# A change to a kernel

A Trainium2 kernel in Tile. Each change is traced through the code before it is run; then its result is given, and at the end why.

## The inputs

From the reference program:

~~~python
D_MODEL = 1024
BATCH = 1
SEQ = 1024
DEPTH = 1
GRID_W = 64
HEAD_DIM = 64
D_MIX = D_MODEL
C_WIDTH = D_MIX // 4
A_WIDTH = ((D_MIX - C_WIDTH) // 2 // HEAD_DIM) * HEAD_DIM
B_WIDTH = D_MIX - C_WIDTH - A_WIDTH
A_HEADS = A_WIDTH // HEAD_DIM
B_HEADS = B_WIDTH // HEAD_DIM
NA_KH = 8
NA_KW = 16
POOL_WINDOWS = (2, 4, 8, 16)
N_POOL_GROUPS = 4
POOL_CH = C_WIDTH // N_POOL_GROUPS
R_W = 32
R_A = 32
R_G = 64
DECAY_SCALE = math.exp(-0.5)
GN_EPS = 64e-5
IN_WIDTH = 3 * A_WIDTH + 3 * B_WIDTH + R_W + R_A + R_G + C_WIDTH
N_GROUPS = 4
EXPERTS_PER_GROUP = 8
N_EXPERTS = N_GROUPS * EXPERTS_PER_GROUP
TOP_K = 2
D_EXPERT = 512
MOE_BLOCK = 128
ALPHA = (2 * DEPTH) ** 0.25
BETA = (8 * DEPTH) ** -0.25
LN_EPS = 1e-5
NEG_INF = -1e30
kernel_name = "hybrid_natten_rwkv7_pool_hmoe_encoder"
~~~

The reference program's inputs, by name, type and shape:

~~~text
x: float32 [1, 1024, 1024]
c: float32 [1, 1024]
w_mod: float32 [1, 1024, 6144]
b_mod: float32 [1, 6144]
w_in: float32 [1, 1024, 2688]
na_rpb: float32 [1, 6, 15, 31]
rw_conv: float32 [1, 3, 1152]
rw_w0: float32 [1, 2, 384]
rw_w_up: float32 [1, 2, 32, 384]
rw_a0: float32 [1, 2, 384]
rw_a_up: float32 [1, 2, 32, 384]
rw_g_up: float32 [1, 64, 384]
rw_k_k: float32 [1, 384]
rw_k_a: float32 [1, 384]
rw_r_k: float32 [1, 6, 64]
rw_gn_gain: float32 [1, 384]
rw_gn_bias: float32 [1, 384]
pool_w: float32 [1, 4, 64, 64]
pool_scale: float32 [1, 256]
w_out: float32 [1, 1024, 1024]
ln1_gain: float32 [1, 1024]
ln1_bias: float32 [1, 1024]
ln2_gain: float32 [1, 1024]
ln2_bias: float32 [1, 1024]
moe_w_group: float32 [1, 1024, 4]
moe_b_group: float32 [1, 4]
moe_w_expert: float32 [1, 1024, 32]
moe_b_expert: float32 [1, 32]
moe_w_gate: float32 [1, 32, 1024, 512]
moe_w_up: float32 [1, 32, 1024, 512]
moe_w_down: float32 [1, 32, 512, 1024]
~~~

## The kernel

This version passes the check below. Parts that the changes do not touch are left out, as marked.

~~~python
import itertools
import math
from contextlib import ExitStack, nullcontext
import numpy as np
import concourse.bass as bass
import concourse.tile as tile
from concourse import mybir
F32 = mybir.dt.float32
F32R = mybir.dt.float32r
I32 = mybir.dt.int32
AF = mybir.ActivationFunctionType
OP = mybir.AluOpType
AX = mybir.AxisListType
PSUM = bass.MemoryType.PSUM
DRAM = bass.MemoryType.DRAM
D = 1024
S = 1024
NH = 384
# ... lines 19 to 21 left out
ALPHA = 2.0 ** 0.25
LN_EPS = 1e-5
GN_EPS = 64e-5
NB, NPRE, NX, NY, NP = 3, 3, 4, 3, 50
NEG = -1e30
_CONST_COLS = {}
def _consts():
    blocks = []
    pos = 0
    def add(name, a):
        nonlocal pos
        a = np.asarray(a, np.float32)
        assert a.shape[0] == 128
        _CONST_COLS[name] = (pos, a.shape[1])
        blocks.append(a)
        pos += a.shape[1]
# ... lines 38 to 68 left out
    cs = np.clip(q - 8, 0, 48)
    add("colmask", np.where((kc >= cs) & (kc < cs + 16), 0.0, NEG))
    t = np.arange(S)
    ed = np.zeros((128, 2, 16), np.float32)
    iv = np.zeros((128, 2), np.float32)
    for g, win in enumerate((2, 4, 8, 16)):
        lo = np.clip(t - win // 2, 0, S - 1)
        hi = np.clip(t + win // 2 - 1, 0, S - 1)
        rc = (1.0 / (hi - lo + 1)).astype(np.float32)
        rows = slice(64 * (g % 2), 64 * (g % 2) + 64)
        ed[rows, g // 2, :8] = rc[:8]
        ed[rows, g // 2, 8:] = rc[-8:]
        iv[rows, g // 2] = 1.0 / win
    add("pedge", ed.reshape(128, 32))
    add("pinv", iv)
    add("iota128", np.broadcast_to(np.arange(128), (128, 128)))
# ... lines 85 to 91 stand in the diff
    add("m3", np.broadcast_to((128 * np.arange(8)[:, None] + np.array([0, 32, 64])).reshape(1, 24), (128, 24)))
    add("before", np.broadcast_to(2 * np.arange(1, 16) + (3 - NPRE), (128, 15)))
    return np.ascontiguousarray(np.concatenate(blocks, axis=1))
XTB, WAT, WMB, UB, WB = 2, (3, 5, 7), 3, 2, 3
NPE, UACT, AHEAD = 2, 1, 2
_CONSTS = _consts()
_NCOL = _CONSTS.shape[1]
# ... lines 99 to 105 stand in the diff
F0, FS, SOLVE, INV, OUT = 17, ((1,), (1,), (1, 0)), 2, 13, 1
W0 = 3
class Builder:
    def __init__(self, nc, I, out):
        self.nc, self.I, self.out = nc, I, out
    def setup(self):
        nc, tc, I = self.nc, self.tc, self.I
        self.cp = self.ctx.enter_context(tc.tile_pool(name="cp", bufs=1))
        self.dram = self.ctx.enter_context(tc.tile_pool(name="dram", bufs=1, space=DRAM))
        cst = self.cst
        nc.sync.dma_start(cst[:, 0:256], I["consts"][:, 0:256])
        self.C = {k: cst[:, a:a + n] for k, (a, n) in _CONST_COLS.items()}
        self.C["iota32"] = self.C["iota128"][:, 0:32]
        eps = self.cp.tile([128, 4], F32, name="eps")
        nc.vector.memset(eps[:, 0:1], LN_EPS)
        nc.vector.memset(eps[:, 1:2], GN_EPS)
        nc.vector.memset(eps[:, 2:3], 0.0)
        self.eps = eps
    def columns(self):
        nc, I = self.nc, self.I
# ... lines 126 to 144 left out
        self.fc = self.cp.tile([128, 2, 3, 16], F32, name="fc")
    def split(self, pool, src, shape, tag, bufs, eng=None):
# ... lines 147 to 170 left out
    def mod_acc(self, pool, c0, n, acc, bufs, eng=None):
        nc, I = self.nc, self.I
# ... lines 173 to 180 left out
    def phase1(self):
        nc, tc, I, C = self.nc, self.tc, self.I, self.C
        ident = C["ident"]
        dt = lambda n, *s: self.dram.tile(list(s), F32, name=n)
        hd = self.hd = dt("hd", 18, 128, S)
        self.wd = dt("wd", 2, 3, 128, 2, 1040)
        self.zrd, self.bkd = dt("zrd", 3, 2, 128, 2048), dt("bkd", 3, 2, 128, 2048)
        self.vtd, self.bgd = dt("vtd", 3, 64, 16, 128), dt("bgd", 3, 128, 2, S)
        pool = lambda n, bufs=1, **k: tc.tile_pool(name=n, bufs=bufs, reuse_waits="tile", **k)
        with ExitStack() as ctx:
# ... lines 191 to 197 left out
            with pool("xs", 2, side="right") as xs:
# ... lines 199 to 204 left out
                bc = xs.tile([128, 2, 8], F32, name="bc", bufs=1)
# ... lines 206 to 227 left out
                pgs = [[ps.tile([128, 512], F32, name="pg", bufs=4) for _ in range(2)] for _ in range(2)]
                pgs.append([ps.tile([128, 512], F32, name="pt", bufs=3) for _ in range(2)])
                m1 = xs.tile([128, 2, 8], F32, name="m1", bufs=1)
                after = got.ins
                def modulate(k):
                    wm = xs.tile([128, 2, 8, 128], F32, name="wm", bufs=WMB)
                    acc = xs.tile([128, 2, 128], F32, name="acc")
# ... lines 235 to 251 left out
                    for i in range(2):
                        x, sh, sc = xnT[i][:, k, :], m1[:, 0, k:k + 1], m1[:, 1, k:k + 1]
# ... lines 254 to 283 left out
            def gemm(c0, evac):
                wh, wl = self.load_w(wp, c0)
                for nh in range(2):
                    pg = ps.tile([128, 512], F32, name="pg", bufs=4)
# ... lines 288 to 290 left out
            def heads(first, hp, part=(1, 0, 2)):
                for i in part:
                    h = st.tile([128, S], F32, name="h")
                    gemm(NH * (first + i) + 128 * hp,
                         lambda nh, ns, pg: nc.scalar.activation(h[:, ns], pg, AF.Copy,
                                                                 scale=0.125 if first + i == 0 else 1.0))
                    nc.sync.dma_start(hd[3 * (first + i) + hp], h)
            with pool("lb", side="right") as lb:
# ... lines 299 to 301 left out
                def done(n, evac, also=None):
# ... lines 303 to 329 left out
    def layer_norm(self, pool, src, dst, act=False):
# ... lines 331 to 343 left out
    def norm_rows(self, pool, src, sums, junk, dst, gain, bias, alone, out_sum):
        nc, n = self.nc, -1.0 / D
        mv = pool.tile([128, 4], F32, name="mv", bufs=6)
        if sums.shape[1] == 2:
            nc.vector.tensor_scalar(mv[:, 0:1], sums[:, 0:1], sums[:, 1:2], n, op0=OP.add, op1=OP.mult)
        else:
            nc.vector.tensor_scalar(mv[:, 0:1], sums, n, None, op0=OP.mult)
        nc.scalar.activation(junk, src, AF.Square, bias=mv[:, 0:1], accum_out=mv[:, 1:2])
        nc.scalar.activation(mv[:, 2:3], mv[:, 1:2], AF.Sqrt, bias=self.eps[:, 0:1], scale=1.0 / D)
        nc.vector.reciprocal(mv[:, 3:4], mv[:, 2:3])
        if alone:
            for h in range(2):
                c = slice(512 * h, 512 * h + 512)
                nc.vector.scalar_tensor_tensor(dst[:, c], src[:, c], mv[:, 0:1], gain[:, c], op0=OP.add, op1=OP.mult)
                nc.vector.scalar_tensor_tensor(dst[:, c], dst[:, c], mv[:, 3:4], bias[:, c], op0=OP.mult, op1=OP.add,
                                               accum_out=out_sum[:, h:h + 1] if out_sum is not None else None)
            return
        nc.vector.tensor_mul(mv[:, 1:2], mv[:, 0:1], mv[:, 3:4])
        nc.scalar.activation(dst, src, AF.Identity, bias=mv[:, 1:2], scale=mv[:, 3:4])
        nc.gpsimd.tensor_mul(dst, dst, gain)
        if out_sum is None:
            nc.vector.tensor_add(dst, dst, bias)
        else:
            nc.vector.scalar_tensor_tensor(dst, dst, 1.0, bias, op0=OP.mult, op1=OP.add, accum_out=out_sum)
    def mod_rest(self, mr, ps):
        nc, C = self.nc, self.C
        for i in range(4):
            for q in range(4):
                c0 = 2048 + 1024 * i + 256 * q
                acc = mr.tile([128, 256], F32, name="acc2")
# ... lines 374 to 383 left out
        nc, C = self.nc, self.C
# ... lines 385 to 409 left out
        for nh in range(2):
# ... lines 411 to 418 left out
        nc, I = self.nc, self.I
# ... lines 420 to 434 left out
    def low_rank(self, lb, nh, pg):
        nc, ns, al = self.nc, slice(512 * nh, 512 * nh + 512), slice(32, 64)
# ... lines 437 to 445 left out
        nc.scalar.activation(t, pg, AF.Tanh, scale=0.5)
# ... lines 447 to 451 left out
    def lora(self, ps, lb):
        nc, C = self.nc, self.C
        for d in range(2):
            sig = lb.tile([128, 8, NH], F32, name="sig")
            for tt in range(8):
                pg = ps.tile([128, NH], F32, name="pg", bufs=4)
# ... lines 458 to 481 left out
    def natten_bias(self):
        nc, tc, I = self.nc, self.tc, self.I
        self.rpbd = self.dram.tile([90, 64, 128], F32, name="rpbd")
        with tc.tile_pool(name="rp", bufs=1) as rp:
# ... lines 486 to 490 left out
    def natten(self, hp, at, ps):
        nc, tc, C = self.nc, self.tc, self.C
        bank = self.bank
        bias = at.tile([128, 15, 64], F32, name="bias")
# ... lines 495 to 508 left out
                nc.tensor.transpose(pt[:, 128 * j:128 * j + 128], vT[:, 128 * c:128 * c + 128], C["ident"])
# ... lines 510 to 546 left out
                        nc.tensor.transpose(pt[:, 128 * j:128 * j + 128], p[:, 128 * (g + j):128 * (g + j) + 128], C["ident"])
# ... lines 548 to 569 left out
        nc, C = self.nc, self.C
# ... lines 571 to 584 left out
        nc.scalar.activation(sq, k, AF.Square, scale=self.kk_c[:, hp:hp + 1])
# ... lines 586 to 597 left out
        for nh in range(2):
# ... lines 599 to 612 left out
                nc.tensor.transpose(pv[:, 128 * j:128 * j + 128], v[:, 128 * tt:128 * tt + 128], C["ident"])
# ... lines 614 to 646 left out
        for nh in range(2):
# ... lines 648 to 661 left out
        nc, C = self.nc, self.C
# ... lines 663 to 684 left out
    def rwkv_solve(self, am, rp, first=False):
        nc, C = self.nc, self.C
# ... lines 687 to 701 left out
        T = rp.tile([128, 32, 32], F32, name="T")
# ... lines 703 to 717 left out
    def rwkv_inverse(self, am, t, rp, tp, ps):
        nc, C = self.nc, self.C
# ... lines 720 to 722 left out
        tt = tp.tile([128, 16, 2, 64], F32, name="tt", bufs=2)
# ... lines 724 to 737 left out
        for g in range(4):
            lo, y1 = self.lo, self.y1
# ... lines 740 to 743 left out
            py = ps.tile([128, 4, 64], F32, name="g")
# ... lines 745 to 758 left out
    def rwkv_scan(self, hp, am, tt, rp, ps, after, yp=None):
        nc, C = self.nc, self.C
# ... lines 761 to 777 left out
                    nc.tensor.transpose(pk[:, j], bk[:, j], C["ident"])
# ... lines 779 to 782 left out
        def direction(d):
# ... lines 784 to 814 left out
            for step in range(16):
# ... lines 816 to 819 left out
                fc = self.fc[:, d, hp, 4 * g + j:4 * g + j + 1]
# ... lines 821 to 869 left out
    def rwkv_out(self, hp, y, rp, ps, to=None):
        nc, C = self.nc, self.C
# ... lines 872 to 887 left out
        for nh in range(2):
            ns = slice(512 * nh, 512 * nh + 512)
# ... lines 890 to 895 left out
                self.gate = nc.tensor.transpose(pt[:, j], y[:, 4 * nh + j], C["ident"]).ins
# ... lines 897 to 904 left out
    def phase3_weights(self, p3, wp, mk):
        nc, I = self.nc, self.I
# ... lines 907 to 912 left out
        self.rows = p3.tile([128, 3, D], F32, name="rows")
# ... lines 914 to 922 left out
    def phase3(self, p3, wo, mk, ps):
        nc, tc, I, C = self.nc, self.tc, self.I, self.C
        rows = self.rows
        with ExitStack() as ctx:
            def first(x, **k):
                p = ctx.enter_context(tc.tile_pool(name=f"w{x}", bufs=1, reuse_waits="tile", **k))
# ... lines 929 to 933 left out
            wk = ctx.enter_context(tc.tile_pool(name="wk", bufs=2, reuse_waits="tile"))
# ... lines 935 to 937 left out
            def load(tt):
                ts = slice(128 * tt, 128 * tt + 128)
# ... lines 940 to 949 left out
            def project(tt):
# ... lines 951 to 961 left out
                sm = wk.tile([128, 4], F32, name="sm", bufs=4)
                for nh in range(2):
                    ns = slice(512 * nh, 512 * nh + 512)
                    pg = ps.tile([128, 512], F32, name="pg")
# ... lines 966 to 970 left out
                    nc.vector.scalar_tensor_tensor(t[:, ns], t[:, ns], ALPHA, pg, op0=OP.mult, op1=OP.add,
                                                   accum_out=sm[:, nh:nh + 1])
# ... lines 973 to 976 left out
            def norms(tt, x1, sm, cum):
                ts = slice(128 * tt, 128 * tt + 128)
# ... lines 979 to 989 left out
                        nc.tensor.transpose(pt[:, j], u[:, 128 * k:128 * k + 128], C["ident"])
                    nc.scalar.copy(uT[kh], pt)
                pl = ps.tile([128, 36], F32, name="pg" if tt >= PLG else "pl")
# ... lines 993 to 995 left out
            done = []
# ... lines 997 to 1006 left out
    def expert_parts(self, x, w, parts):
        for i in parts:
            src = self.I[("moe_w_gate", "moe_w_up", "moe_w_down")[i]][0, x]
            yield w[i], src.rearrange("(p k) n -> p k n", k=8) if i < 2 else src.rearrange("(j p) n -> p j n", p=128)
    def expert_load(self, x, w, parts):
        for dst, src in self.expert_parts(x, w, parts):
            self.nc.sync.dma_start(dst, src)
    def route_tile(self, tt, pl, cum, wk, ps):
        nc, C = self.nc, self.C
        V = nc.vector
        ix, pos, mx, ge = (self.rs[n] for n in ("ix", "pos", "mx", "ge"))
# ... lines 1018 to 1020 left out
        def first_max(src, n, m, i):
# ... lines 1022 to 1024 left out
            V.tensor_tensor_reduce(out=c, in0=c, in1=iota[:, 0:n], scale=1.0, scalar=1e30, op0=OP.add, op1=OP.min,
                                   accum_out=i)
# ... lines 1027 to 1030 left out
        pen = tile(4, "pen")
# ... lines 1032 to 1058 left out
        for j in range(2):
            c = tile(32, "c32")
            V.tensor_tensor_reduce(out=c, in0=pc[:, 0:32], in1=oh[j], scale=1.0, scalar=0.0, op0=OP.mult, op1=OP.add,
                                   accum_out=pos[:, j, tt:tt + 1])
# ... lines 1063 to 1070 left out
    def router(self, tc):
        nc, I = self.nc, self.I
        self.rtc = tc
        with ExitStack() as ctx:
            p = ctx.enter_context(tc.tile_pool(name="rt", bufs=1))
            ps = ctx.enter_context(tc.tile_pool(name="psr", bufs=2, space=PSUM))
            self.expert_load(2, (self.wg[2], self.wu[2], self.wd[2]), range(3))
            self.route(p, ps)
    def route(self, p, ps):
        nc, C = self.nc, self.C
        n = [0]
        def T(*shape, dt=F32):
            n[0] += 1
            return p.tile([128, *shape], dt, name=f"rt{n[0]}")
        V = nc.vector
        S1 = V.tensor_single_scalar
        bc = lambda a, m: a[:, :, None].to_broadcast([128, a.shape[1], m])
# ... lines 1088 to 1093 stand in the diff
        nbi = T(33, dt=I32)
        V.tensor_copy(nbi, cnt)
        S1(nbi, nbi, 127, op=OP.add)
        S1(nbi, nbi, 7, op=OP.arith_shift_right)
        nA, nV, hot, nB, key = T(33), T(33), T(33), T(33), T(33)
        V.tensor_copy(nA, nbi)
        V.tensor_scalar(hot, cnt, 128.0, None, op0=OP.is_gt)
        V.scalar_tensor_tensor(nA, C["kbase"], 0.0, nA, op0=OP.is_ge, op1=OP.add)
        V.scalar_tensor_tensor(nA, nA, 1.0, hot, op0=OP.subtract, op1=OP.mult)
        V.tensor_sub(nV, nA, hot)
        V.scalar_tensor_tensor(key, cnt, -32.0, C["kbase"], op0=OP.mult, op1=OP.add)
        V.scalar_tensor_tensor(nB, cnt, 0.0, hot, op0=OP.is_gt, op1=OP.subtract)
        V.scalar_tensor_tensor(nB, C["kbase"], NPRE - 0.5, nB, op0=OP.is_gt, op1=OP.mult)
        tot = T(2)
# ... lines 1108 to 1114 left out
        V.tensor_reduce(col(3), w[E], axis=AX.X, op=OP.add)
        V.tensor_scalar(col(5), col(3), 2.0, float(3 - NPRE) + 4096.0, op0=OP.mult, op1=OP.add)
        V.scalar_tensor_tensor(col(5), hot[E, 32:33], -4096.0, col(5), op0=OP.mult, op1=OP.add)
        oh = T(32)
        V.tensor_scalar(oh[E], C["ident"][E, 0:32], col(5), None, op0=OP.mult)
        pz = ps.tile([128, 512], F32, name="pg", bufs=4)
        nc.tensor.matmul(pz[0:32, 96:128], C["ones"][E, 0:32], oh[E], start=True, stop=True)
        di, dj = T(16, dt=I32), T(16, dt=I32)
        row, un = T(16), T(16)
        V.tensor_copy(di, fl(self.rs["pos"]))
        S1(dj, di, 127, op=OP.bitwise_and)
        V.tensor_copy(row, dj)
        ohr, ohs = T(16, 128), T(16, 128, dt=F32R)
        for j in range(16):
            last = nc.gpsimd.tensor_scalar(ohr[:, j], C["iota128"], row[:, j:j + 1], None, op0=OP.is_equal)
            nc.scalar.activation(ohs[:, j], ohr[:, j], AF.Copy, scale=C["orow1"][:, j:j + 1])
        S1(di, di, 7, op=OP.arith_shift_right)
        V.tensor_copy(un, di)
# ... lines 1133 to 1140 stand in the diff
        V.tensor_reduce(col(1), w[E], axis=AX.X, op=OP.add)
        V.tensor_scalar(w[E, 0:15], C["before"][E], col(1), None, op0=OP.is_le)
        V.tensor_reduce(col(2), w[E, 0:15], axis=AX.X, op=OP.add)
        V.scalar_tensor_tensor(col(2), col(2), tot[E, 0:1], col(1), op0=OP.min, op1=OP.add)
        V.tensor_scalar(w[E], pz[E, 96:128], col(1), None, op0=OP.is_le)
        V.tensor_reduce(col(1), w[E], axis=AX.X, op=OP.add)
        V.scalar_tensor_tensor(col(2), col(1), float(NPRE), col(2), op0=OP.add, op1=OP.add)
        V.scalar_tensor_tensor(col(2), col(2), ec(3), ec(2), op0=OP.mult, op1=OP.add)
        V.scalar_tensor_tensor(q[E, 6:7], col(0), 1.0, ec(4), op0=OP.add, op1=OP.subtract)
        V.scalar_tensor_tensor(q[E, 7:8], col(3), 1.0, ec(4), op0=OP.add, op1=OP.subtract)
# ... lines 1151 to 1153 left out
        V.scalar_tensor_tensor(col(4), col(7), 64.0, col(6), op0=OP.mult, op1=OP.add)
        oh = T(32)
        V.tensor_scalar(oh[E], C["ident"][E, 0:32], col(4), None, op0=OP.mult)
        nc.tensor.matmul(pz[:, 64:96], C["ones"][E], oh[E], start=True, stop=True)
        pos, m8 = T(8), T(8)
# ... lines 1159 to 1164 stand in the diff
        pa, mm = T(16), T(16)
        V.tensor_reduce(pa, ohe, axis=AX.X, op=OP.add)
        V.tensor_copy(di, pa)
        S1(dj, di, 63, op=OP.bitwise_and)
        V.tensor_copy(pa, dj)
        S1(di, di, 6, op=OP.arith_shift_right)
# ... lines 1171 to 1175 left out
        blk = T(16, NP, dt=F32R)
        V.tensor_tensor(blk, bc(pa, NP), C["iota128"][:, None, 0:NP].to_broadcast([128, 16, NP]), op=OP.is_equal)
        pi = ps.tile([128, 512], F32, name="pg", bufs=4)
        for j in range(16):
            nc.tensor.matmul(pi[:, 0:NP], ohs[:, j], blk[:, j], start=j == 0, stop=j == 15)
# ... lines 1181 to 1183 left out
        V.tensor_scalar(ex[E], ty[E], 1.0, None, op0=OP.min)
        V.scalar_tensor_tensor(ty[E], ex[E], ec(1), ty[E], op0=OP.mult, op1=OP.add)
        ohp, ohn = T(8, NP), T(NP)
        V.tensor_tensor(ohp[E], C["iota128"][E, None, 0:NP].to_broadcast([32, 8, NP]),
                        pos[E, :, None].to_broadcast([32, 8, NP]), op=OP.is_equal)
        V.tensor_tensor(ohp[E], ohp[E], ty[E, :, None].to_broadcast([32, 8, NP]), op=OP.mult)
        V.tensor_reduce(ohn[E], ohp[E].rearrange("p a b -> p b a"), axis=AX.X, op=OP.add)
        nc.tensor.matmul(pz[0:1, 0:NP], C["ones"][E, 0:1], ohn[E], start=True, stop=True)
        cd = self.code
        cs, ce, cl = cd[0:1, 0:NP], cd[0:1, NP:2 * NP], cd[0:1, 2 * NP:3 * NP]
        V.tensor_copy(cl, pz[0:1, 0:NP])
        V.tensor_tensor(cl[:, 0:NPRE], cl[:, 0:NPRE], low, op=OP.max)
        S1(cs, cl, 3, op=OP.bitwise_and)
        S1(ce, cl, 2, op=OP.arith_shift_right)
        S1(cl, cs, 1, op=OP.min)
# ... lines 1199 to 1225 stand in the diff
        self.setup()
        self.mixd = self.dram.tile([7, 128, S], F32, name="mixd")
        self.phase1()
        pool = lambda n, **k: tc.tile_pool(name=n, bufs=1, reuse_waits="tile", **k)
        with pool("ps2", space=PSUM) as ps0:
            with ExitStack() as left:
                rp = left.enter_context(pool("rw"))
                class ps:
                    tile = staticmethod(lambda shape, dt, name: ps0.tile(shape, dt, name=name, bufs=2))
                with pool("ri", side="right") as ri, pool("at", side="right") as at:
                    self.lo = ri.tile([128, 4, 128], F32, name="lo")
                    self.y1 = ri.tile([128, 4, 128], F32, name="y1")
                    self.sn = [[rp.tile([128, 128], F32, name=f"sn{d}{i}") for i in range(2)] for d in range(2)]
                    for t in [self.lo, self.y1] + self.sn[0] + self.sn[1]:
# ... lines 1240 to 1251 left out
                mk = wo.enter_context(tc.tile_pool(name="mk", bufs=2, reuse_waits="tile", side="right"))
# ... lines 1253 to 1255 left out
                gates = self.gates[-G_STEPS - 1:-1], self.gates[-1], self.gate
# ... lines 1257 to 1262 left out
    def plan(self, am, ri, rp, ps, bank, fill):
# ... lines 1264 to 1270 left out
        tt = self.rwkv_inverse(am[0], t, ri, rp, ps)
# ... lines 1272 to 1301 left out
        self.gates.append(self.gate)
        self.y = y
    def experts(self):
        nc, I = self.nc, self.I
        ctx = ExitStack()
# ... lines 1307 to 1315 stand in the diff
        hT = sb("m_hT", [128, 512])
        pgu = [pt(f"m_pgu{i}") for i in range(2)]
        pT = [pt(f"m_pT{i}") for i in range(2)]
# ... lines 1319 to 1325 stand in the diff
            sems[n] = ctx.enter_context(nc.semaphore("m_" + n))
        sem = sems.__getitem__
        W = [I["moe_w_gate"][0], I["moe_w_up"][0], I["moe_w_down"][0]]
        SIZES = ((3, 128), (2, 64), (1, 32))
        SURE = S * 2 // 128
        def size(e, g):
            return e.snap(e.value_load(code[0:1, g:g + 1], min_val=0, max_val=3))
# ... lines 1333 to 1344 left out
        def go_on(e, g, new, end, step):
            if g + 1 < SURE:
                step(g + 1)
            elif g + 1 == NP:
                end()
            else:
                with e.If(new == 0):
                    end()
                with e.If(new > 0):
                    step(g + 1)
        def pipeline(e, rows, head, down, turn):
# ... lines 1356 to 1366 left out
            by_size(e, c, lambda t: rows(0, t))
            step(0, None, c)
        def wait(e, name, v):
            if v:
                e.wait_ge(sem(name), v)
        with nc.Block() as blk:
            @blk.sync
            def _(e):
                sent = []
                def load(dst, src, name, n, on=None):
                    if len(sent) >= 2:
                        e.wait_ge(*sent[-2])
                    e.dma_start(dst, src, cond=on).then_inc(sem(name), 16)
                    sent.append((sem(name), 16 * n))
                def finish(g):
# ... lines 1382 to 1394 stand in the diff
                    if g < NPRE:
                        for x in "GUD":
                            e.sem_inc(sem(f"{x}{b}"), 16)
                    else:
                        on = e.snap(e.value_load(code[0:1, 2 * NP + g:2 * NP + g + 1], min_val=0, max_val=1)) > 0
                        ev = e.snap(e.value_load(code[0:1, NP + g:NP + g + 1], min_val=0, max_val=31))
                        gu = lambda w: w[bass.ds(ev, 1)].rearrange("o (p k) n -> p (o k) n", k=8)
                        wait(e, "gu1", max(g - NB + 1, 0))
                        load(wg[b], gu(W[0]), f"G{b}", n, on)
                        load(wu[b], gu(W[1]), f"U{b}", n, on)
                        wait(e, "y1", max(g - NB + 1, 0))
                        load(wd[b], W[2][bass.ds(ev, 1)].rearrange("o (j p) n -> p (o j) n", p=128), f"D{b}", n, on)
# ... lines 1407 to 1413 stand in the diff
                c = []
                def gather(g, c):
                    by_size(e, c, lambda t: e.indirect_dma_start(
                        out=xg[0:t, g % NX], out_offset=None, in_=self.u2d, in_offset=off(idx[0:t, g:g + 1]),
                        bounds_check=S - 1, oob_is_err=False).then_inc(sem(f"xg{g % NX}"), 16))
# ... lines 1419 to 1428 stand in the diff
                def step(g, c):
                    rows_out(g, c[0])
                    if g + NX < NP:
                        c = c + [size(e, g + NX)]
                        def refill():
# ... lines 1434 to 1445 stand in the diff
                def rows(g, t):
                    e.wait_ge(sem(f"xg{g % NX}"), 16 * (g // NX + 1))
                    for hf in range(2):
                        for j in range(4):
                            k = 4 * hf + j
                            i = e.transpose(pT[hf][:, t * j:t * j + t], xg[0:t, g % NX, k:D:8], ident[0:t, 0:t])
                        i.then_inc(sem(f"T{hf}"), 1)
                def parts(b, t):
                    return (((0, wu[b], 0), (64, wg[b], 0)) if t == 64 else
                            ((0, wu[b], 0), (32, wu[b], 256), (64, wg[b], 0), (96, wg[b], 256)))
                def head(g, t):
                    b, n = g % NB, g // NB + 1
                    e.wait_ge(sem("xT"), 2 * g + 2)
# ... lines 1459 to 1467 left out
                    else:
                        n = 8 * t
                        e.sem_inc(sem("gu0"), 1)
# ... lines 1471 to 1473 left out
                        i.then_inc(sem("gu1"), 1)
                def turn(g, t):
# ... lines 1476 to 1479 left out
                    i.then_inc(sem("ht"), 1)
                def down(g, t):
                    b = g % NB
                    e.wait_ge(sem("hs"), g + 1)
                    wait(e, "e0", g)
                    wait(e, "e1", g)
                    e.wait_ge(sem(f"D{b}"), 16 * (g // NB + 1))
                    if t == 128:
                        for f in range(4):
                            for nh in range(2):
                                i = mm(py[nh], hT[:, 128 * f:128 * f + 128], wd[b][:, f, 512 * nh:512 * nh + 512],
                                       start=f == 0, stop=f == 3)
                                if f == 3:
                                    i.then_inc(sem(f"y{nh}"), 1)
                    else:
                        n = 8 * t
                        for a in range(64 // t):
                            for j in range(n // 128):
                                f = a * n // 128 + j
                                for o in range(0, 128, t):
                                    c = o // t * n
                                    i = mm(py[0][o:o + t, 0:n], hT[:, 64 * j + t * a:64 * j + t * a + t],
                                           wd[b][:, f, c:c + n], start=f == 0, stop=f == 3)
                                    if f == 3 and o in (64 - t, 128 - t):
                                        i.then_inc(sem(f"y{o // 64}"), 1)
                pipeline(e, rows, head, down, turn)
            def evac_T(e, g, t, hf):
                e.wait_ge(sem(f"T{hf}"), g + 1)
                (e.tensor_copy if hf else e.copy)(
                    xT[:, 4 * hf:4 * hf + 4, 0:t],
                    pT[hf][:, 0:4 * t].rearrange("p (k t) -> p k t", k=4)).then_inc(sem("xT"), 1)
            def out(e, g, t, q):
# ... lines 1512 to 1524 stand in the diff
                def head(g, t):
                    if t == 128:
                        for q in range(2):
                            e.wait_ge(sem(f"gu{q}"), g + 1)
                            e.activation(sil[:, 256 * q:256 * q + 256], pgu[q][:, 0:256], AF.Silu).then_inc(sem("sil"), 1)
                    else:
                        e.wait_ge(sem("gu1"), g + 1)
                        e.activation(sil[0:64, 0:8 * t], pgu[0][64:128, 0:8 * t], AF.Silu).then_inc(sem("sil"), 2)
                def turn(g, t):
# ... lines 1534 to 1541 stand in the diff
                    wait(e, "ht", g)
                    if t == 128:
                        for q in range(2):
                            e.wait_ge(sem("sil"), 2 * g + 1 + q)
                            c = slice(256 * q, 256 * q + 256)
                            e.tensor_mul(h[:, c], sil[:, c], pgu[q][:, 256:512]).then_inc(sem("h"), 1)
                    else:
                        n = 8 * t
# ... lines 1550 to 1592 stand in the diff
        "moe_b_expert", "moe_w_gate", "moe_w_up", "moe_w_down"]
def build(nc, I, out):
    dram = lambda n, shape, dt=F32: nc.dram_tensor(n, shape, dt, kind="Internal").ap()
# ... lines 1596 to 1610 stand in the diff
    with ExitStack() as ctx:
        sb = lambda n, shape: ctx.enter_context(nc.sbuf_tensor(n, shape, F32)).ap()
        at = lambda t: nc.lookup_mloc(t.tensor).addr
        sbr = lambda n, shape: ctx.enter_context(nc.sbuf_tensor(n, shape, F32, side="right")).ap()
        w0, w1 = b.placed
        mark = sb("mark", [128, 8])
        sb("gap", [128, (at(w0) - at(mark)) // 4 - 8])
        assert at(sb("hold0", [128, 12288])) == at(w0)
        mark = sbr("markr", [128, 8])
        n = (at(mark) - at(w1)) // 4 - 12288
        assert n >= NX * D
        b.xg = sbr("m_xg", [128, NX, D])
        sbr("gapr", [128, n - NX * D])
        assert at(sbr("hold1", [128, 12288])) == at(w1)
        b.wg, b.wu, b.wd = zip(*[b.expert_views(w[:, 0:12288].rearrange("p (i n) -> p i n", i=3))
                                 for w in (w0, w1, sb("w2", [128, 12288]))])
        with tile.TileContext(nc, schedule_with_timeline_sim=True) as tc:
# ... lines 1628 to 1635 stand in the diff
    import concourse.bacc as bacc
    from concourse.bass_utils import run_bass_kernel_spmd
    nc = bacc.Bacc("TRN2", target_bir_lowering=False, num_devices=1)
    arrays, I = {}, {}
    for name in _INS + ["consts"]:
        a = _CONSTS if name == "consts" else np.ascontiguousarray(inputs[name])
        arrays[f"in_{name}_dram"] = a
        I[name] = nc.dram_tensor(f"in_{name}_dram", a.shape, mybir.dt.from_np(a.dtype), kind="ExternalInput").ap()
    out = nc.dram_tensor("out_0_dram", (1, S, D), F32, kind="ExternalOutput").ap()
# ... lines 1645 to 1647 left out
~~~

## The check

Each version is built for the chip and then run in the instruction-level simulator with its race detector on. The run must end, and the outputs must be finite and agree with the reference within bounds. A version can fail by a data race, a semaphore race, a deadlock, NaN or inf, wrong values, a read of memory that it has not written, or a refusal by the build. The simulator fills memory that was never written with NaN and refuses most reads of bytes that still belong to an earlier tile. Tile gives a tile its slot at its first write; tiles of one tag take their slots in the order in which the code first writes them, while other ready work may be reordered; a deadlock over slots is found when the kernel is built. The race detector takes semaphore waits and drains, with what follows from them, as order. Queue order serves between TensorE's matmuls and transposes, except in the row-tile case below; on another engine it does not order a compute instruction's write after an earlier compute instruction's read, whatever the distance. It also counts as data races, when nothing orders them, two engines on one PSUM bank and 32-partition quadrant, reads included; two matmuls from different row tiles of one tiling mode into one bank and quadrant; and two Pool instructions in which different Q7 cores both read or both write the same 16 partitions, the cores being counted from each operand's start partition. A wait on an engine's compute instruction covers its earlier compute instructions. Most reads of SBUF or PSUM bytes last written under another tensor's name are refused, padding included.

## Change 1, to the kernel above

~~~diff
--- before.py
+++ after.py
@@ -85,7 +85,7 @@
     add("stri", p[:, None] < p[None, :])
     add("tok1", p[:, None] + 1)
     add("orow1", 2 * (p[:, None] + 128 * (np.arange(16) % 8)[None, :]) + np.arange(16)[None, :] // 8 + 1)
-    add("pen", np.where(p[:, None] == 0, [[1.0, 2 * S + 1]], 4096.0))
+    add("pen", np.where(p[:, None] == 0, [[1.0]], 4096.0))
     e33 = np.concatenate([np.broadcast_to(np.arange(32), (128, 32)), p[:, None]], axis=1)
     add("kbase", e33 - 1e6 * (e33 == 0))
     add("ecol", np.stack([p, 4 * p, np.where(p < NPRE, p, 0), p >= NPRE, p == 0], axis=1))
@@ -99,7 +99,7 @@
 NSV = 3
 BEGIN = 14
 MB, LA = 2, 2
-NL, FAL, DGV = 2, 7, 2
+LONE = 6
 ALONE, BEHIND, PLG = 6, 1, 6
 WOE = (0,) * 8
 G_STEPS, G_PER, G_LAST = 6, 1, 8
@@ -1088,6 +1088,7 @@
         fl = lambda a: a.rearrange("p a b -> p (a b)")
         cnt = self.rs["cnt"]
         E = slice(0, 32)
+        V.memset(self.leps, LN_EPS / ALPHA ** 2)
         low = p.tile([1, NPRE], I32, name="low")
         for x in range(NPRE):
             nc.gpsimd.memset(low[:, x:x + 1], 4 * x + 1)
@@ -1133,8 +1134,15 @@
         ohe = T(16, 32)
         V.tensor_tensor(ohe, C["iota32"][:, None, :].to_broadcast([128, 16, 32]), bc(fl(self.rs["ix"]), 32),
                         op=OP.is_equal)
+        ge, mx = self.rs["ge"], self.rs["mx"]
+        pg, d, gates = T(8), T(8), T(2, 8)
+        nc.scalar.activation(ge, ge, AF.Exp)
         with self.rtc.issue_after(last.ins):
+            nc.gpsimd.tensor_sub(d, mx[:, 1], mx[:, 0])
+            nc.gpsimd.tensor_add(ge[:, :, 0:2], ge[:, :, 0:2], ge[:, :, 2:4])
+            nc.gpsimd.tensor_add(pg[:, :, None], ge[:, :, 0:1], ge[:, :, 1:2])
             nc.gpsimd.memset(self.xg, 0.0)
+        nc.scalar.activation(d, d, AF.Exp)
         V.scalar_tensor_tensor(w[E], key[E, 0:32], key[E, 32:33], nA[E, 0:32], op0=OP.is_lt, op1=OP.mult)
         V.tensor_reduce(col(0), w[E], axis=AX.X, op=OP.add)
         V.scalar_tensor_tensor(w[E], C["iota32"][E], ec(0), nB[E, 0:32], op0=OP.is_lt, op1=OP.mult)
@@ -1159,6 +1167,10 @@
         V.tensor_scalar(pos[E], C["iota32"][E, 0:8], col(6), None, op0=OP.add)
         V.tensor_scalar(m8[E], C["iota32"][E, 0:8], col(7), 2.0, op0=OP.add, op1=OP.mult)
         V.scalar_tensor_tensor(pos[E], m8[E], tot[E, 1:2], pos[E], op0=OP.min, op1=OP.add)
+        V.scalar_tensor_tensor(pg, d, 1.0, pg, op0=OP.add, op1=OP.mult)
+        V.tensor_scalar(pg, pg, ALPHA, None, op0=OP.mult)
+        V.reciprocal(gates[:, 0], pg)
+        V.tensor_mul(gates[:, 1], gates[:, 0], d)
         base = T(32)
         V.tensor_copy(base, pz[:, 64:96])
         V.tensor_mul(ohe, ohe, base[:, None, :].to_broadcast([128, 16, 32]))
@@ -1199,27 +1211,17 @@
         new = p.tile([1, NP], I32, name="new")
         V.tensor_tensor(new[:, 0:NP - NB], ce[:, NB:NP], ce[:, 0:NP - NB], op=OP.not_equal)
         V.tensor_tensor(cl[:, NB:NP], cl[:, NB:NP], new[:, 0:NP - NB], op=OP.mult)
-        emp, gat, trash = T(NP), T(NP), T(NP)
-        nc.gpsimd.tensor_scalar(trash, C["iota128"][:, 0:NP], C["pen"][:, 1:2], None, op0=OP.add)
+        emp, gat = T(NP), T(NP)
         ii = self.idx
         V.tensor_scalar(emp, pi[:, 0:NP], 0.0, C["pen"][:, 0:1], op0=OP.is_equal, op1=OP.mult)
         V.scalar_tensor_tensor(gat, pi[:, 0:NP], -1.0, emp, op0=OP.add, op1=OP.add)
-        V.tensor_copy(ii[:, NP:2 * NP], gat)
-        S1(ii[:, 0:NP], ii[:, NP:2 * NP], 1, op=OP.arith_shift_right)
-        V.scalar_tensor_tensor(emp, pi[:, 0:NP], 0.0, trash, op0=OP.is_equal, op1=OP.mult)
-        V.scalar_tensor_tensor(gat, pi[:, 0:NP], -1.0, emp, op0=OP.add, op1=OP.add)
-        V.tensor_copy(ii[:, NP:2 * NP], gat)
-        ge, mx = self.rs["ge"], self.rs["mx"]
-        nc.scalar.activation(ge, ge, AF.Exp)
-        pg, d, gates = T(8), T(8), T(2, 8)
-        nc.gpsimd.tensor_add(ge[:, :, 0:2], ge[:, :, 0:2], ge[:, :, 2:4])
-        nc.gpsimd.tensor_add(pg[:, :, None], ge[:, :, 0:1], ge[:, :, 1:2])
-        nc.gpsimd.tensor_sub(d, mx[:, 1], mx[:, 0])
-        nc.scalar.activation(d, d, AF.Exp)
-        V.scalar_tensor_tensor(pg, d, 1.0, pg, op0=OP.add, op1=OP.mult)
-        V.reciprocal(gates[:, 0], pg)
-        V.tensor_mul(gates[:, 1], gates[:, 0], d)
-        nc.sync.dma_start(self.gate_d, fl(gates))
+        V.tensor_copy(ii, gat)
+        S1(ii, ii, 1, op=OP.arith_shift_right)
+        blg = T(16, NP)
+        nc.gpsimd.tensor_tensor(blg, blk.bitcast(F32), bc(fl(gates), NP), op=OP.mult)
+        for j in range(16):
+            nc.tensor.matmul(pi[:, 64:64 + NP], ohr[:, j], blg[:, j], start=j == 0, stop=j == 15)
+        nc.scalar.copy(self.gs, pi[:, 64:64 + NP])
     def mixer(self, ctx, tc):
         nc = self.nc
         self.ctx, self.tc = ctx, tc
@@ -1307,9 +1309,12 @@
         sb = lambda n, shape, dt=F32: ctx.enter_context(nc.sbuf_tensor(n, shape, dt)).ap()
         pt = lambda n: ctx.enter_context(nc.psum_tensor(n, [128, 512], F32)).ap()
         wg, wu, wd = self.wg, self.wu, self.wd
-        self.x1_late = [w.rearrange("p (t k) n -> p t (k n)", k=2) for w in wu[1:]]
-        idx, code, ident, xg = self.idx, self.code, self.C["ident"], self.xg
+        idx, code, ident, xg, gs = self.idx, self.code, self.C["ident"], self.xg, self.gs
         y = sb("m_y", [128, NY, D])
+        g2 = sb("m_g2", [128, D])
+        ls = sb("m_ls", [128, 8, 16])
+        gain, bias = self.late[:, 0], self.late[:, 1]
+        acc = [w[:, 2 * i:2 * i + 2].rearrange("p k n -> p (k n)") for w in (wg[0], wu[0]) for i in range(4)]
         xT = sb("m_xT", [128, 8, 128])
         sil = sb("m_sil", [128, 512])
         h = sb("m_h", [128, 512])
@@ -1319,7 +1324,8 @@
         ph = pt("m_ph")
         py = [pt(f"m_py{i}") for i in range(2)]
         sems = {}
-        names = ["T0", "T1", "xT", "gu0", "gu1", "sil", "h", "ht", "hs", "y0", "y1", "e0", "e1", "late"]
+        names = ["T0", "T1", "xT", "gu0", "gu1", "sil", "h", "ht", "hs", "y0", "y1", "e0", "e1", "late", "g2", "gm", "done", "o"]
+        names += [f"l{i}" for i in range(8)] + [f"f{x}" for x in ("stat", "sd", "rs", "n", "g", "a")]
         names += [f"{w}{b}" for w in "GUD" for b in range(NB)]
         names += [f"xg{b}" for b in range(NX)] + [f"sc{b}" for b in range(NY)]
         for n in names:
@@ -1382,13 +1388,8 @@
                     for x in sent[-3:]:
                         e.wait_ge(*x)
                     wait(e, "T1", g + 1)
-                    late = [self.rows_d[3]] + [I[n][0:1, :].to_broadcast([128, D]) for n in ("ln2_gain", "ln2_bias")]
-                    for i, src in enumerate(late + [self.x1d[0:128, :]]):
-                        e.dma_start(self.late[:, i], src).then_inc(sem("late"), 16)
-                    wait(e, "gu1", g - (g - 1) % NB + 1)
-                    e.dma_start(self.x1_late[0][:, 0:NL], self.x1d[128:128 + 128 * NL, :].rearrange("(t p) d -> p t d", p=128)
-                                ).then_inc(sem("late"), 16)
-                    e.wait_ge(sem("late"), 80)
+                    for i, n in enumerate(("ln2_gain", "ln2_bias")):
+                        e.dma_start(self.late[:, i], I[n][0:1, :].to_broadcast([128, D])).then_inc(sem("late"), 16)
                 def step(g):
                     b, n = g % NB, g // NB + 1
                     new = size(e, g + 1) if SURE <= g + 1 < NP else None
@@ -1407,7 +1408,15 @@
                     m = len(sent)
                     go_on(e, g, new, lambda: finish(g), step)
                     del sent[m:]
+                e.dma_start(g2, self.rows_d[3]).then_inc(sem("g2"), 16)
                 step(0)
+                e.wait_ge(sem("done"), 1)
+                for tt in range(8):
+                    e.dma_start(acc[tt], self.x1d[128 * tt:128 * tt + 128, :]).then_inc(sem(f"l{tt}"), 16)
+                for tt in range(8):
+                    e.wait_ge(sem("fa"), tt + 1)
+                    e.dma_start(self.out[0, 128 * tt:128 * tt + 128, :], acc[tt]).then_inc(sem("o"), 16)
+                e.wait_ge(sem("o"), 128)
             @blk.gpsimd
             def _(e):
                 off = lambda a: bass.IndirectOffsetOnAxis(ap=a, axis=0)
@@ -1419,10 +1428,17 @@
                 def rows_out(g, c):
                     def send(t):
                         e.wait_ge(sem("e0"), g + 1)
+                        if g == 0:
+                            e.wait_ge(sem("g2"), 16)
+                        e.tensor_mul(y[0:t, g % NY, 0:512], y[0:t, g % NY, 0:512], g2[0:t, 0:512]
+                                     ).then_inc(sem("gm"), 1)
+                        e.wait_ge(sem("gm"), g + 1)
                         e.wait_ge(sem("e1"), g + 1)
+                        if g:
+                            landed(g - 1)
                         e.indirect_dma_start(
-                            out=self.ys_d, out_offset=off(idx[0:t, NP + g:NP + g + 1]), in_=y[0:t, g % NY], in_offset=None,
-                            bounds_check=2 * S + NPRE - 1, oob_is_err=False).then_inc(sem(f"sc{g % NY}"), 16)
+                            out=self.x1d, out_offset=off(idx[0:t, g:g + 1]), in_=y[0:t, g % NY], in_offset=None,
+                            bounds_check=S - 1, oob_is_err=False, compute_op=OP.add).then_inc(sem(f"sc{g % NY}"), 16)
                     by_size(e, c, send)
                 def landed(g):
                     wait(e, f"sc{g % NY}", 16 * (g // NY + 1))
@@ -1434,12 +1450,17 @@
                             wait(e, "T1", g + 1)
                             gather(g + NX, c[NX])
                         if_any(e, c[NX], g + NX, refill)
-                    go_on(e, g, c[1] if g + 1 < NP else None, lambda: [landed(k) for k in range(g - NY + 1, g + 1)],
+                    go_on(e, g, c[1] if g + 1 < NP else None, lambda: landed(g),
                           lambda k: step(k, c[1:]))
                 for g in range(NX):
                     c.append(size(e, g))
                     gather(g, c[g])
                 step(0, c)
+                e.sem_inc(sem("done"), 1)
+                e.wait_ge(sem("late"), 32)
+                for tt in range(LONE):
+                    e.wait_ge(sem("fn"), tt + 1)
+                    e.tensor_mul(acc[tt], acc[tt], gain).then_inc(sem("fg"), 1)
             @blk.tensor
             def _(e):
                 mm = e.matmul
@@ -1512,13 +1533,20 @@
                 e.wait_ge(sem(f"y{q}"), g + 1)
                 if g >= NY:
                     e.wait_ge(sem(f"sc{g % NY}"), 16 * (g // NY))
-                copy = e.tensor_copy if q else e.copy
+                def gated(p, r, n):
+                    c = slice(r, r + n)
+                    if q:
+                        return e.scalar_tensor_tensor(y[0:t, g % NY, c], p, gs[0:t, g:g + 1], g2[0:t, c],
+                                                      op0=OP.mult, op1=OP.mult)
+                    return e.activation(y[0:t, g % NY, c], p, AF.Copy, scale=gs[0:t, g:g + 1])
+                if q and g == 0:
+                    e.wait_ge(sem("g2"), 16)
                 if t == 128:
-                    i = copy(y[:, g % NY, 512 * q:512 * q + 512], py[q])
+                    i = gated(py[q], 512 * q, 512)
                 else:
                     n = 8 * t
                     for j in range(64 * q // t, 64 * (q + 1) // t):
-                        i = copy(y[0:t, g % NY, n * j:n * j + n], py[0][t * j:t * j + t, 0:n])
+                        i = gated(py[0][t * j:t * j + t, 0:n], n * j, n)
                 i.then_inc(sem(f"e{q}"), 1)
             @blk.scalar
             def _(e):
@@ -1534,8 +1562,17 @@
                     n = 512 if t == 128 else 4 * t
                     e.wait_ge(sem("ht"), g + 1)
                     e.copy(hT[:, 0:n], ph[:, 0:n]).then_inc(sem("hs"), 1)
+                def scale(tt):
+                    e.wait_ge(sem("frs"), tt + 1)
+                    e.activation(acc[tt], acc[tt], AF.Identity, bias=ls[:, tt, 13:14], scale=ls[:, tt, 15:16]
+                                 ).then_inc(sem("fn"), 1)
                 e.activation(sil[0:1, 0:1], ident[0:1, 0:1], AF.Silu)
                 pipeline(e, lambda g, t: evac_T(e, g, t, 0), head, lambda g, t: out(e, g, t, 0), turn)
+                for tt in range(8):
+                    e.wait_ge(sem("fstat"), tt + 1)
+                    e.activation(ls[:, tt, 14:15], ls[:, tt, 13:14], AF.Sqrt, bias=self.leps).then_inc(sem("fsd"), 1)
+                    if 0 < tt <= LONE:
+                        scale(tt - 1)
             @blk.vector
             def _(e):
                 def head(g, t):
@@ -1550,43 +1587,39 @@
                         e.wait_ge(sem("sil"), 2 * g + 2)
                         e.tensor_mul(h[0:64, 0:n], sil[0:64, 0:n], pgu[0][0:64, 0:n]).then_inc(sem("h"), 2)
                 pipeline(e, lambda g, t: evac_T(e, g, t, 1), head, lambda g, t: out(e, g, t, 1), None)
+                def stats(tt):
+                    e.wait_ge(sem(f"l{tt}"), 16)
+                    for h in range(2):
+                        e.bn_stats(ls[:, tt, 6 * h:6 * h + 6], acc[tt][:, 512 * h:512 * h + 512])
+                    e.bn_aggr(ls[:, tt, 12:14], ls[:, tt, 0:12].rearrange("p (a b) -> p a b", a=2)
+                              ).then_inc(sem("fstat"), 1)
+                def rstd(tt):
+                    e.wait_ge(sem("fsd"), tt + 1)
+                    i = e.reciprocal(ls[:, tt, 15:16], ls[:, tt, 14:15])
+                    if tt < LONE:
+                        i = e.scalar_tensor_tensor(ls[:, tt, 13:14], ls[:, tt, 12:13], -1.0, ls[:, tt, 15:16],
+                                                   op0=OP.mult, op1=OP.mult)
+                    i.then_inc(sem("frs"), 1)
+                def add(tt):
+                    if tt < LONE:
+                        e.wait_ge(sem("fg"), tt + 1)
+                        e.tensor_add(acc[tt], acc[tt], bias).then_inc(sem("fa"), 1)
+                        return
+                    e.scalar_tensor_tensor(acc[tt], acc[tt], ls[:, tt, 12:13], gain, op0=OP.subtract, op1=OP.mult)
+                    e.scalar_tensor_tensor(acc[tt], acc[tt], ls[:, tt, 15:16], bias, op0=OP.mult, op1=OP.add
+                                           ).then_inc(sem("fa"), 1)
+                for tt in range(8):
+                    if tt == 0:
+                        e.wait_ge(sem("late"), 32)
+                    stats(tt)
+                    if tt:
+                        rstd(tt - 1)
+                    if tt > 2:
+                        add(tt - 3)
+                rstd(7)
+                for tt in range(5, 8):
+                    add(tt)
         ctx.close()
-    def final(self, tc):
-        nc, I = self.nc, self.I
-        with ExitStack() as ctx:
-            cp = ctx.enter_context(tc.tile_pool(name="fc", bufs=1))
-            wk = ctx.enter_context(tc.tile_pool(name="fw", bufs=3))
-            ps = ctx.enter_context(tc.tile_pool(name="fp", bufs=6, space=PSUM))
-            self.eps = cp.tile([128, 1], F32, name="eps")
-            nc.vector.memset(self.eps, LN_EPS)
-            gt = cp.tile([128, 16], F32, name="gt")
-            nc.sync.dma_start(gt, self.gate_d)
-            dg = cp.tile([128, 16, 128], F32, name="dg")
-            for i in range(16):
-                i = 8 * (i % 2) + i // 2
-                (nc.vector if i % 8 < DGV else nc.gpsimd).tensor_scalar_mul(dg[:, i], self.C["ident"], gt[:, i:i + 1])
-            rows = self.late
-            yall = [w.rearrange("p (t j k) n -> p t j (k n)", t=2, j=2) for w in self.wg + self.wu[:1]]
-            fall = self.wd[0:2]
-            for tt in range(8):
-                ts = slice(128 * tt, 128 * tt + 128)
-                ys = yall[tt // 2][:, tt % 2]
-                nc.sync.dma_start(ys, self.ys_d[256 * tt:256 * tt + 256, :].rearrange("(t j) n -> t j n", j=2))
-                x = self.x1_late[(tt - 1) // 4][:, (tt - 1) % 4] if tt else rows[:, 3]
-                if tt > NL:
-                    nc.sync.dma_start(x, self.x1d[ts, :])
-                f, o = fall[tt // 4][:, tt % 4], ys[:, 0]
-                sm = wk.tile([128, 2], F32, name="sm")
-                for nh in range(2):
-                    ns = slice(512 * nh, 512 * nh + 512)
-                    pf = ps.tile([128, 512], F32, name="pf")
-                    for j in range(2):
-                        nc.tensor.matmul(pf, dg[:, tt + 8 * j], ys[:, j, ns], start=j == 0, stop=j == 1)
-                    nc.vector.tensor_mul(f[:, ns], pf, rows[:, 0, ns])
-                    nc.vector.scalar_tensor_tensor(f[:, ns], x[:, ns], ALPHA, f[:, ns], op0=OP.mult, op1=OP.add,
-                                                   accum_out=sm[:, nh:nh + 1])
-                self.norm_rows(wk, f, sm, ys[:, 1], o, rows[:, 1], rows[:, 2], tt >= FAL, None)
-                nc.sync.dma_start(self.out[0, ts, :], o)
 _INS = ["x", "c", "w_mod", "b_mod", "w_in", "na_rpb", "rw_conv", "rw_w0", "rw_w_up", "rw_a0", "rw_a_up", "rw_g_up",
         "rw_k_k", "rw_k_a", "rw_r_k", "rw_gn_gain", "rw_gn_bias", "pool_w", "pool_scale", "w_out",
         "ln1_gain", "ln1_bias", "ln2_gain", "ln2_bias", "moe_w_group", "moe_b_group", "moe_w_expert",
@@ -1596,15 +1629,15 @@
     b = Builder(nc, I, out)
     b.x1d = dram("x1_s", (S, D))
     b.u2d = dram("u2_s", (S, D))
-    b.ys_d = dram("ys_s", (2 * S + NPRE, D))
     b.rows_d = dram("rows_s", (4, 128, D))
-    b.gate_d = dram("gate_s", (128, 16))
     keep = ExitStack()
     b.cst = keep.enter_context(nc.sbuf_tensor("cst", [128, _NCOL], F32)).ap()
     rs = keep.enter_context(nc.sbuf_tensor("rs", [128, 113], F32)).ap()
     b.rs = {n: rs[:, 16 * i:16 * i + 16].rearrange("p (j t) -> p j t", j=2) for i, n in enumerate(("ix", "pos", "mx"))}
     b.rs.update(ge=rs[:, 48:80].rearrange("p (t g) -> p t g", g=4), cnt=rs[:, 80:113])
-    b.idx = keep.enter_context(nc.sbuf_tensor("m_idx", [128, 2 * NP], I32)).ap()
+    b.idx = keep.enter_context(nc.sbuf_tensor("m_idx", [128, NP], I32)).ap()
+    b.gs = keep.enter_context(nc.sbuf_tensor("m_gs", [128, NP], F32)).ap()
+    b.leps = keep.enter_context(nc.sbuf_tensor("m_le", [128, 1], F32)).ap()
     b.code = keep.enter_context(nc.sbuf_tensor("m_code", [1, 3 * NP], I32)).ap()
     with tile.TileContext(nc, schedule_with_timeline_sim=True) as tc, ExitStack() as ctx:
         b.mixer(ctx, tc)
@@ -1628,8 +1661,6 @@
             b.router(tc)
         b.late = b.xg
         b.experts()
-        with tile.TileContext(nc, schedule_with_timeline_sim=True) as tc:
-            b.final(tc)
     keep.close()
     return b
 def kernel(**inputs):
~~~

### Trace

1. Hunks in order.
- `pen` shrinks to one column; `LONE = 6` replaces `NL, FAL, DGV`.
- `route`: a memset of the new `leps`; the gate arithmetic moves up and gains a factor `ALPHA`; `idx` shrinks to `[128, NP]`; a new matmul group writes `pi[:, 64:114]`, copied to the new `gs`.
- `experts`: new SBUF `g2`, `ls`; `acc[0..7]` alias `wg[0]`, `wu[0]`; new semaphores `g2, gm, done, o, l0..l7, fstat, fsd, frs, fn, fg, fa`.
- Sync: `finish` loads only gain and bias into `late`; after `done` it loads `x1d` into `acc` and stores `acc` after `fa`.
- GpSimd: multiplies `y[.., 0:512]` by `g2`, then scatters into `x1d` with `compute_op=OP.add`.
- `out`: gated evacuation of `py`.
- Scalar and Vector: a raw-Bass layer-norm tail.
- `final`, `ys_d` and `gate_d` are removed.

2. Does the second group in `pi` spoil the first? The first group ends at `j == 15` and TensorE keeps program order. The Trainium skill, "PSUM — Partial Sum Buffer", says the first matmul of a group clears bits and not data, so columns 0:50 keep their values. Tile serialises the Vector reads of that bank against the new writes. `ohr` is 0/1, `blg` holds the gate in the slot's column, so `gs[row, unit]` is the gate, and 0 for an empty row. `blg` is made on GpSimd from SBUF operands, which is legal.

3. Is the arithmetic the same? The old result was LN(ALPHA·x + g2·Σ gate·y) with `LN_EPS`. The new one is LN(x + g2·Σ (gate/ALPHA)·y) with `LN_EPS / ALPHA ** 2`. Dividing the argument by ALPHA divides the variance by ALPHA², so the two agree. `ii = (pi - 1) >> 1` with `orow1 = 2*token + j + 1` gives the token.

4. Can a scatter repeat an index? An empty row has `pi == 0`. For p > 0, `gat = -1 + 4096 = 4095`, index 2047, beyond `bounds_check=S - 1`, dropped. For p = 0, `gat = 0`, index 0, with `gs = 0`, so zero times a finite value is added to token 0; `xg` was zeroed by the memset. Row 0 is empty only in a unit with no tokens, so index 0 appears once there. The two experts of one token lie in different units.

5. Do two accumulating scatters overlap? `if g: landed(g - 1)` stands before each DMA: g=1 waits `sc0 >= 16`, g=4 waits `sc0 >= 32` (scatter 3, slot 0), g=49 waits `sc0 >= 272` (scatter 48). The chain ends in `landed(g)` before `e.sem_inc(sem("done"), 1)`, and Sync waits `done >= 1` before reading `x1d`. That order is closed.

6. Slot `y[:, g % NY]` and `g2`. Scalar writes columns 0:512 and raises `e0`; GpSimd waits `e0 >= g + 1`, multiplies, waits `gm >= g + 1` and `e1 >= g + 1`, then sends. For t=64, n=512: q=0 gives j=0, columns 0:512. For t=32, n=256: q=0 gives j=0,1, columns 0:512; q=1 gives 512:1024. The halves stay disjoint. Reuse at g=3 waits `sc0 >= 16`, which follows `gm`. Both readers of `g2` wait `g2 >= 16` at g=0.

7. Are `wg[0]`, `wu[0]` free when `acc` is loaded? `done` follows `e0`/`e1` of the last g, which follow `y0`/`y1`, TensorE instructions later than every gate/up matmul. `finish` waits the last three weight loads, `sent[-3:]`, and `load` throttles the earlier ones. `acc` uses the tensor's own name. `late` aliases `xg` under `wait(e, "T1", g + 1)`, as before. The removed `wait_ge(late, 80)` is replaced by `late >= 32` on GpSimd and Vector, the sum of both DMAs.

8. Semaphore counts of the tail. `fstat` and `fsd` reach 8. `frs` counts rstd(0..7). Scalar runs `scale(tt - 1)` for tt=1..6, so `fn` reaches 6, matching the GpSimd loop of `LONE` = 6 and `fg` = 6. Vector at tt=3 runs add(0), waiting `fg >= 1`, fed by scale(0), fed by rstd(0) at tt=1. add(0..4) run in the loop, add(5..7) after it, so `fa` reaches 8 in order and `o` reaches 128. No cycle arises.

9. Neighbours on Vector in `stats(0)`. `e.bn_stats(ls[:, tt, 6 * h:6 * h + 6], ...)` writes `ls[:, 0, 0:6]`, then `ls[:, 0, 6:12]`. The next instruction, `e.bn_aggr(ls[:, tt, 12:14], ls[:, tt, 0:12]...)`, reads both. Is there a wait between them? The only wait in `stats` is `l{tt} >= 16`, before the writes; neither `bn_stats` carries `then_inc`, and no drain follows. This code is inside `nc.Block()`, where Tile adds no semaphores. The Trainium skill, "VectorE: DVE Perf Modes", warns that the per-instruction pipeline flush does not make a same-engine read-after-write safe: a statistic just written was read stale by the next instruction without a semaphore. So the read of `ls[:, 0, 6:12]` directly after its write has no order behind it, for every tt.

10. The same pattern recurs. In `rstd(tt)` for tt < 6, `e.reciprocal(ls[:, tt, 15:16], ...)` is followed at once by a `scalar_tensor_tensor` that reads `ls[:, tt, 15:16]`; the increment sits only on the second. In `add(6)` and `add(7)` the second `scalar_tensor_tensor` reads and rewrites `acc[tt]` straight after the first wrote it. In add(7) the scalar `ls[:, 7, 15:16]` comes from rstd(7), with add(5) and add(6) between; add(5) waits `fg >= 6`, which follows only `frs >= 6`, so no wait covers rstd(7).

11. Cross-engine pairs in the tail. Sqrt waits `fstat`; the overwrite of `ls[:, tt, 13:14]` waits `fsd`, after the Sqrt read; `scale` waits `frs`, which covers the earlier `bn_stats` reads of `acc[tt]`; the store waits `fa`. These are ordered.

12. Build. `g2` and `ls` add 4096 + 512 bytes per partition, `gs` and `leps` add 204, `idx` drops 200, `blg` adds 3200 in the router. The total cannot be formed from the printed lines. The accumulating DMA is issued from GpSimd, which the Trainium skill, "DMA: Bandwidth & Descriptors", requires for accumulation.

13. Weighing. The routing, the scatter chain, the semaphore counts and the algebra close. The unordered Vector pairs of steps 9 and 10 occur on every schedule, the first at `stats(0)`, where `bn_aggr` reads what `bn_stats` has just written with no wait or drain. The check counts only waits and drains as order outside TensorE, so a data race on `ls` is expected first. A pass would need the detector to accept queue order for a same-engine read after write; a refusal for space is a lesser possibility.

Verdict before the run: it fails with a data race (chance of passing: 17 in 100).

### Result

The version failed with a data race.

~~~text
RaceCondition: Single-core race (core 0)
READ(m_ls) without proper synchronization with prior op WRITE(m_ls) which is DVE instruction #1861, but this READ is only synchronized with DVE instructions through #1860.
Prior Instruction I-41123 : DVE BNStats wait:S[m_l0]>=16 out=[dt.float32@m_ls_set:[[128, 128], [1, 6]]] in=[dt.float32@w0_7635_set:[[12288, 128], [1, 512]]] 
Current Instruction I-41125 : DVE BNStatsAggregate out=[dt.float32@m_ls_set+12:[[128, 128], [1, 2]]] in=[dt.float32@m_ls_set:[[128, 128], [1, 12]]]  update:S[m_fstat]++1
~~~

## Trying a fix

Step 9 found this fault: I-41123, DVE #1861, is the first `bn_stats` of `stats(0)`, and I-41125 is its `bn_aggr`, covered only through #1860. Waits must follow both `bn_stats` and, for step 10's pairs, the `reciprocal` in `rstd` and the first instruction of the two in `add`.

~~~diff
--- before.py
+++ after.py
@@ -1326,5 +1326,5 @@
         sems = {}
         names = ["T0", "T1", "xT", "gu0", "gu1", "sil", "h", "ht", "hs", "y0", "y1", "e0", "e1", "late", "g2", "gm", "done", "o"]
-        names += [f"l{i}" for i in range(8)] + [f"f{x}" for x in ("stat", "sd", "rs", "n", "g", "a")]
+        names += [f"l{i}" for i in range(8)] + [f"f{x}" for x in ("stat", "sd", "rs", "n", "g", "a", "v")]
         names += [f"{w}{b}" for w in "GUD" for b in range(NB)]
         names += [f"xg{b}" for b in range(NX)] + [f"sc{b}" for b in range(NY)]
@@ -1588,8 +1588,14 @@
                         e.tensor_mul(h[0:64, 0:n], sil[0:64, 0:n], pgu[0][0:64, 0:n]).then_inc(sem("h"), 2)
                 pipeline(e, lambda g, t: evac_T(e, g, t, 1), head, lambda g, t: out(e, g, t, 1), None)
+                ticks = []
+                def settle(i):
+                    ticks.append(1)
+                    i.then_inc(sem("fv"), 1)
+                    e.wait_ge(sem("fv"), len(ticks))
                 def stats(tt):
                     e.wait_ge(sem(f"l{tt}"), 16)
                     for h in range(2):
-                        e.bn_stats(ls[:, tt, 6 * h:6 * h + 6], acc[tt][:, 512 * h:512 * h + 512])
+                        i = e.bn_stats(ls[:, tt, 6 * h:6 * h + 6], acc[tt][:, 512 * h:512 * h + 512])
+                    settle(i)
                     e.bn_aggr(ls[:, tt, 12:14], ls[:, tt, 0:12].rearrange("p (a b) -> p a b", a=2)
                               ).then_inc(sem("fstat"), 1)
@@ -1598,4 +1604,5 @@
                     i = e.reciprocal(ls[:, tt, 15:16], ls[:, tt, 14:15])
                     if tt < LONE:
+                        settle(i)
                         i = e.scalar_tensor_tensor(ls[:, tt, 13:14], ls[:, tt, 12:13], -1.0, ls[:, tt, 15:16],
                                                    op0=OP.mult, op1=OP.mult)
@@ -1606,5 +1613,5 @@
                         e.tensor_add(acc[tt], acc[tt], bias).then_inc(sem("fa"), 1)
                         return
-                    e.scalar_tensor_tensor(acc[tt], acc[tt], ls[:, tt, 12:13], gain, op0=OP.subtract, op1=OP.mult)
+                    settle(e.scalar_tensor_tensor(acc[tt], acc[tt], ls[:, tt, 12:13], gain, op0=OP.subtract, op1=OP.mult))
                     e.scalar_tensor_tensor(acc[tt], acc[tt], ls[:, tt, 15:16], bias, op0=OP.mult, op1=OP.add
                                            ).then_inc(sem("fa"), 1)
~~~

Each wait on `fv` covers the marked Vector instruction and the earlier ones, so `rstd(7)` is also covered before the second instruction of `add(7)`. The count reaches 8 + 6 + 2 = 16, and every increment stands before its own wait, so no cycle arises. One semaphore is added and no memory. The risk left is a fault later in the tail or a wrong value that the race hid; a pass is likelier. Chance of passing: 83 in 100.

The patched version passed the check.

The run confirms that the reported race is gone and that no other fault shows in the check; the patched version was not run on a chip. The patch cures the fault: each wait on `fv` is a completion wait before a dependent read. It gives up only back-to-back issue of those Vector pairs and keeps the whole change. No run tested the waits in `rstd` and `add` alone.

## Why change 1 failed

The rule comes from the message: a VectorE read is ordered after an earlier VectorE write only by synchronisation, and inside `nc.Block()` the kernel supplies it. The removed `final` normalised through `norm_rows` under a `TileContext`, which generated such waits.

The Trainium skill, "VectorE: DVE Perf Modes", measured stale reads between consecutive DVE instructions without a semaphore, but says one intervening DVE instruction removes them. The named pair has one between, which the check does not accept as order. The second `bn_stats` and the `rstd` reciprocal are adjacent to their readers, so a chip is likely harmed there (not run).

The trace in hindsight. The forecast before the first run was right, by the real cause. Step 9 decided it. It stressed the adjacent write `ls[:, 0, 6:12]`; the message names the first write, columns 0:6, which the step also listed. The result settles step 13's doubts: queue order is not accepted for this read, and the build found space. Step 10's further pairs (the reciprocal in `rstd`, the two instructions in `add`, the uncovered rstd(7)) are all guarded in the patched version; no run reports them. Step 10 left out one more such read: `add(6)` takes the scalar `ls[:, 6, 15:16]` from `rstd(6)`, which no wait covered either; the wait between the two instructions of `add(6)` now covers it. Steps 5, 6 and 7 rested partly on the left-out bodies of `by_size` and `pipeline`, step 4 on left-out routing lines.

To carry over. When work moves from a Tile context into a raw `nc.Block()` engine stream, list each instruction that reads or overwrites what an earlier instruction of the same engine wrote, or overwrites what one read. On an engine other than TensorE, when both are compute instructions, find a drain between the two, or an increment on the earlier instruction or on a compute instruction between them, with a wait before the later instruction that covers this increment, directly or through another engine.
